# A change to a kernel

A Trainium2 kernel in Tile. Each change is traced through the code before it is run; then its result is given, and at the end why.

## The inputs

From the reference program:

~~~python
D_MODEL = 1024
BATCH = 1
SEQ = 256
DEPTH = 1
D_MIX = D_MODEL
ATT_HEADS = 8
HEAD_DIM = 64
D_ATT = ATT_HEADS * HEAD_DIM
D_CONV = D_MIX - D_ATT
DILATED_PATTERNS = ((128, 1), (512, 4), (2048, 16))
ROPE_THETA = 500000.0
ROT_DIM = HEAD_DIM // 4
CONV_WIDTH = 31
N_MEM = 256
XATT_HEADS = 4
XATT_HEAD_DIM = D_MODEL // XATT_HEADS
D_FF = 4 * D_MODEL
D_IN = 3 * D_ATT + 2 * D_CONV
EPS = 1e-6
NEG_INF = -1e30
DEPTH_2 = 2
D_MIX_2 = D_MODEL
DN_HEADS = 6
DN_WIDTH = DN_HEADS * HEAD_DIM
FX_HEADS = 6
FX_WIDTH = FX_HEADS * HEAD_DIM
POOL_GROUPS = 4
POOL_WIDTH = D_MIX_2 - DN_WIDTH - FX_WIDTH
POOL_GROUP_DIM = POOL_WIDTH // POOL_GROUPS
POOL_WINDOWS = (2, 4, 8, 16)
CONV_WIDTH_2 = 4
DN_CHUNK = 64
FX_BLOCK = 128
D_FF_2 = 2816
N_EXPERTS = 8
TOP_K = 2
D_FF_EXPERT = 1536
N_DENSE = (DEPTH_2 + 1) // 2
N_MOE = DEPTH_2 // 2
N_IN = 4 * DN_WIDTH + 2 * DN_HEADS + 3 * FX_WIDTH + FX_HEADS + POOL_WIDTH
F32 = jnp.float32
_drawn_inputs = setup_inputs
def setup_inputs(seed=0):
    out = dict(first_inputs(seed))
    for name, value in second_inputs(seed + 1).items():
        if name != "x":
            out[name + "_2"] = value
    return out
def setup_inputs(seed=0):
    import zlib
    import numpy as np
    out = dict(_drawn_inputs(seed))
    spreads = {}
    factors = {'norm_mix_g': 3.899,
     'conv_ln_g': 3.298,
     'conv_ln_b': 3.757,
     'norm_x_g': 8.0,
     'norm_mem_g': 8.0,
     'dn_onorm_2': 2.81,
     'fx_qnorm_2': 4.902,
     'fx_knorm_2': 7.517,
     'norm_mlp_g': 3.104}
    for name, (base, spread) in spreads.items():
        noise = np.random.default_rng([zlib.crc32(name.encode()), seed]).standard_normal(out[name].shape)
        drawn = base * np.exp(spread * noise) if base else spread * noise
        out[name] = __import__('jax').numpy.asarray(drawn.astype(out[name].dtype))
    for name, factor in factors.items():
        out[name] = (out[name] * factor).astype(out[name].dtype)
    return out
~~~

## The kernel

This version passes the check below. Parts that the changes do not touch are left out, as marked.

~~~python
import math
import numpy as np
import concourse.bass as bass
import concourse.tile as tile
from concourse import mybir
F32 = mybir.dt.float32
F32R = mybir.dt.float32r
I32 = mybir.dt.int32
AF = mybir.ActivationFunctionType
ALU = mybir.AluOpType
AX = mybir.AxisListType
PSUM = bass.MemoryType.PSUM
P = 128
T = 256
D = 1024
KD = D // P
NH1 = 8
HD = 64
NF1 = 32
XH = 4
NH2 = 6
NP2 = NH2 // 2
DF2 = 2816
NF2 = DF2 // P
NE = 8
DFE = 1536
NFE = DFE // P
CW = 31
EPS = 1e-6
BIG = 1e30
BLK = 8
def _sections():
    secs = []
    def stat(sec, name, idx, nts, nk, korder=None):
        secs.append((sec, [(name, idx, k, [(c * P, P)]) for c in nts for k in (korder or range(nk))]))
    def mov(sec, name, idx, c0, n, width, nk):
        secs.append((sec, [(name, idx, k, [(c0 + j * width, width)]) for j in range(n) for k in range(nk)]))
# ... lines 38 to 53 left out
        for n, cnt in (("dk", 3), ("fq", 3), ("fk", 3), ("dq", 3), ("dv", 3), ("dz", 3)):
# ... lines 55 to 68 left out
    blocks, where, total = [], {}, 0
# ... lines 70 to 82 left out
        where[sec] = lst
# ... lines 84 to 95 left out
        dst = flat[o:o + wd * P].reshape(P, wd)
        c = 0
        for name, idx, k, segs in b:
# ... lines 99 to 104 left out
def _fm(v):
    return np.ascontiguousarray(v.reshape(-1, P).T)
def _bc(v):
    return np.broadcast_to(v.reshape(1, -1), (P, v.size))
def _param_cols():
    cols = [("mixg", 8), ("xg", 8), ("memg", 8), ("mlpg", 8), ("fing", 8),
            ("cb", 4), ("clg", 4), ("clb", 4), ("cw", 4 * CW)]
    for l in range(2):
        cols += [(f"n1{l}", 8), (f"n2{l}", 8), (f"dc{l}", 36), (f"on{l}", 1), (f"fq{l}", 1), (f"fk{l}", 1),
                 (f"ps{l}", 2), (f"pw{l}", 128), (f"dt{l}", 6), (f"al{l}", 6), (f"fb{l}", 6)]
    cols += [("rt", 64), ("n2b", D)]
    off, o = {}, 0
    for n, w in cols:
        off[n] = (o, w)
        o += w
    return off, o
# ... lines 121 to 123 left out
    def put(name, v):
        o, w = off[name]
        a[:, o:o + w] = v
# ... lines 127 to 148 left out
    put("n2b", _bc(inp["norm2_2"][1]))
    return a
NC1 = 1536
NBR = 18 + 768
def _const_cols():
    cols = [("qc", 256), ("qs", 256), ("kc", 256), ("ks", 256), ("lm", 512), ("id", 128), ("tri", 256), ("dm", 128),
            ("tu", 128), ("su", 128), ("io", 256), ("md", 128), ("mt", 128), ("eye", 256), ("rc", 512), ("lt", 64)]
    cols += [("br", 18 + 768)]
    off, o = {}, 0
    for n, w in cols:
        off[n] = (o, w)
        o += w
    return off, o
def _consts():
    off, n = _const_cols()
    a = np.zeros((P, n), np.float32)
    def put(name, v):
        o, w = off[name]
        a[:, o:o + w] = v
# ... lines 168 to 174 left out
    c[:half], c[half:2 * half] = cos, cos
    s[:half], s[half:2 * half] = -sin, sin
    c, s = np.concatenate([c, c]), np.concatenate([s, s])
    put("qc", c * HD ** -0.5)
    put("qs", s * HD ** -0.5)
    put("kc", c)
    put("ks", s)
    i = np.arange(T)[:, None]
    j = np.arange(T)[None, :]
    d = np.abs(i - j)
    cnt = np.zeros((T, T))
    for window, dil in ((128, 1), (512, 4), (2048, 16)):
        cnt += (d % dil == 0) & (d // dil <= window // (2 * dil))
    lm = np.where(cnt > 0, np.log(np.maximum(cnt, 1)), -BIG)
    put("lm", lm.reshape(2, P, T).transpose(1, 0, 2).reshape(P, 2 * T))
    r = np.arange(P)[:, None]
    q = np.arange(P)[None, :]
# ... lines 192 to 198 left out
    put("mt", (r // 32 == q // 32) & (r // 16 < q // 16))
    put("eye", np.broadcast_to(np.eye(16).reshape(1, 256), (P, 256)))
    one = np.zeros((P, 18))
    sel = np.zeros((P, 6, P))
    for part in (0, 32):
        one[part:part + 18] = np.eye(18)
        for cc in range(3):
            for jj in range(2):
                sel[part + 2 * cc + jj, cc, 64 * jj:64 * jj + 64] = 1
                sel[part + 6 + 2 * cc + jj, 3 + cc, 64 * jj:64 * jj + 64] = 1
    put("br", np.concatenate([one, sel.reshape(P, 768)], 1))
    rc = np.zeros((P, 2, T))
    for g, w in enumerate((2, 4, 8, 16)):
        rc[64 * (g % 2):64 * (g % 2) + 64, g // 2] = 1.0 / np.minimum(np.arange(1, T + 1), w)
# ... lines 213 to 216 left out
class _Stream:
    def __init__(self, nc, dram, raws, hi, lo, piece=1024):
        _, self.where, self.info, _ = _plan()
        self.nc, self.dram, self.raws, self.pools, self.piece = nc, dram, raws, (hi, lo), piece
        self.n, self.tiles, self.tag = 0, {}, ""
    def load(self, b):
# ... lines 223 to 226 left out
        raw = ring.tile([P, BLK * P], F32, tag="raw", name=f"raw{self.tag}{b}")
        hi = self.pools[0].tile([P, BLK * P], F32R, tag="whi", name=f"whi{self.tag}{b}")
        lo = self.pools[1].tile([P, BLK * P], F32R, tag="wlo", name=f"wlo{self.tag}{b}")
# ... lines 230 to 234 left out
        self.tiles[b] = (hi, lo)
    def take(self, sec):
        for b, o, w in self.where[sec]:
            if b not in self.tiles:
                self.load(b)
            hi, lo = self.tiles[b]
            yield hi[:, o:o + w], lo[:, o:o + w]
def emit(tc, xT, memT, wts, params, consts, out, tap=None):
    nc = tc.nc
    from contextlib import ExitStack
    es = ExitStack()
    def pool(name, bufs=1, space=None, st=None):
        kw = {} if space is None else {"space": space}
        return (st or es).enter_context(tc.tile_pool(name=name, bufs=bufs, **kw))
    cp = pool("cp")
# ... lines 250 to 253 left out
    psD = pool("psD", 3, PSUM)
    psF = pool("psF", 2, PSUM)
    uid = [0]
    def nm(s):
        uid[0] += 1
        return f"{s}_{uid[0]}"
    def tl(p, shape, tag, dt=F32, bufs=None):
        kw = {} if bufs is None else {"bufs": bufs}
        return p.tile(shape, dt, tag=tag, name=nm(tag), **kw)
    def bank(which=None):
        return tl(which or psD, [P, 512], "bank")
    V, S, G, PE = nc.vector, nc.scalar, nc.gpsimd, nc.tensor
    def mm(o, l, r, start=True, stop=True, **kw):
        PE.matmul(o, l, r, start=start, stop=stop, **kw)
    sets = {"E": "exp_and_others", "L": "natural_log_exp_and_others", "S": "silu_and_others"}
# ... lines 269 to 271 left out
    def act_set(new):
        if acts["set"] == new:
            return
        pre = S.preload_act_table_set(sets[new]).ins
        for name in acts["used"]:
            tc.add_manual_dep(pre, name, order, reason="table set")
        acts.update(set=new, pre=pre, used=[])
    def actv(o, i, func, **kw):
        need = serves.get(func)
        if need and (acts["set"] or "-") not in need:
            act_set(need[-1])
        ins = S.activation(o, i, func, **kw).ins
        if need and not acts.get("off"):
            tc.add_manual_dep(ins, acts["pre"].name, order, reason="table set")
            acts["used"].append(ins.name)
    def tt(o, a, b, op, eng=None):
        (eng or V).tensor_tensor(out=o, in0=a, in1=b, op=op)
    def stt(o, a, s, b, op0, op1):
        V.scalar_tensor_tensor(out=o, in0=a, scalar=s, in1=b, op0=op0, op1=op1)
    def ttr(o, a, b, op0, op1, init, acc):
        V.tensor_tensor_reduce(out=o, in0=a, in1=b, op0=op0, op1=op1, scale=1.0, scalar=init, accum_out=acc)
    poff, pn = _param_cols()
    coff, cn = _const_cols()
    pn -= D
    pm = cp.tile([P, pn], F32, name="pm")
    cn -= NBR
    cs = cp.tile([P, cn - NC1], F32, name="cs")
    br = cp.tile([64, NBR], F32R, name="br")
    cs1 = [None]
    def pr(name, a=0, n=None):
        o, w = poff[name]
        return pm[:, o + a:o + (w if n is None else a + n)]
    def cst(name, a=0, n=None):
        o, w = coff[name]
        buf = cs1[0] if o < NC1 else cs
        o -= 0 if o < NC1 else NC1
        return buf[:, o + a:o + (w if n is None else a + n)]
    W = _Stream(nc, wts, [wraw], whi, wlo)
# ... lines 310 to 319 left out
    ones = cp.tile([P, P], F32, name="ones")
    G.memset(ones, 1.0)
    bones = cp.tile([P, P], F32, name="bones")
# ... lines 323 to 325 left out
    pz = [cp.tile([P, 4, P], F32, name=f"pz{c}") for c in range(3)]
    for t in pz:
        G.memset(t, 0.0)
    eps = cp.tile([P, 1], F32, name="eps")
    G.memset(eps, EPS)
    ln8 = cp.tile([P, 1], F32, name="ln8")
    G.memset(ln8, -math.log(8.0))
    ident = cst("id")
    def split(src, hi, lo):
        S.copy(hi, src)
        tt(lo, src, hi.bitcast(F32), ALU.subtract)
    def rsqrt_from(ps, scale, n, tag="rs", bias=None, bufs=3):
        w = tl(sm, [P, n], "lnt" if n == T else "lns")
        actv(w, ps, AF.Ln, bias=eps, scale=scale)
        r = tl(sm, [P, n], tag, bufs=bufs)
        actv(r, w, AF.Exp, bias=0.0 if bias is None else bias, scale=-0.5)
        return r
    def to_cols(r):
        ps = bank(psF)
        for t in range(2):
            PE.transpose(ps[:, t * P:(t + 1) * P], r[:, t * P:(t + 1) * P], ident)
        c = tl(sm, [P, 2], "rcol", bufs=2)
        V.tensor_copy(c, ps[:, 0:T:P])
        return c
    class Norm:
        def __init__(self, g, pe=False):
            self.g, self.pe = g, bank(psF) if pe else None
            self.hi, self.lo, self.acc = [None] * KD, [None] * KD, None
        def chunk(self, c, src, extra=None):
# ... lines 355 to 367 left out
            else:
                a = tl(sm, [P, T], "sqa", bufs=2)
                tt(a, self.acc, sq, ALU.add)
                self.acc = a
        def finish(self, cols=False):
            ps = self.pe
            if ps is None:
                ps = bank(psF)
                mm(ps[:, :T], ones, self.acc)
            self.rstd = rsqrt_from(ps[:, :T], 1.0 / D, T, "rstd", bufs=2)
        def cols(self):
            self.rcol = to_cols(self.rstd)
        def col(self, t):
            return self.rcol[:, t:t + 1]
    def dense_s(sec, hi, lo, nk, evac, nts, hook=None, it=None):
        it = it or W.take(sec)
        for nt in nts:
            ps = bank(psA)[:, :T]
            for k in range(nk):
                wh, wl = next(it)
                mm(ps, wh, hi[k], k == 0, False)
                mm(ps, wh, lo[k], False, False)
                mm(ps, wl, hi[k], False, k == nk - 1)
            evac(nt, ps)
            if hook:
                hook()
        return it
    def dense_m(sec, hi, lo, nk, width, evac, n, hook=None):
# ... lines 396 to 409 left out
    def mids(p, n):
        return ([tl(p, [P, T], f"mhi{c}", F32R) for c in range(n)],
                [tl(p, [P, T], f"mlo{c}", F32R) for c in range(n)])
# ... lines 413 to 415 left out
    with ExitStack() as st:
        at = pool("b1", 1, st=st)
        cs1[0] = at.tile([P, NC1], F32, name="cs1")
# ... lines 419 to 427 left out
        def ev_ag(nt, ps):
            c = nt // 2
            if nt % 2 == 0:
                a = tl(at, [P, T], "ahalf", bufs=2)
                stt(a, ps, 0.5, n1.rstd, ALU.mult, ALU.mult)
                ahalf[c] = a
            else:
                g = tl(at, [P, T], "gate", bufs=2)
                tt(g, ps, n1.rstd, ALU.mult)
                th = tl(at, [P, T], "gth", bufs=2)
                actv(th, g, AF.Tanh, scale=0.5)
                stt(upad[c][:, 15:15 + T], th, 1.0, ahalf[c], ALU.add, ALU.mult)
        dense_s("ag", n1.hi, n1.lo, KD, ev_ag, range(8))
        nc.sync.dma_start(out=cs1[0], in_=consts[:, :NC1])
        nc.sync.dma_start(out=cs, in_=consts[:, NC1:cn])
        brf = at.tile([64, NBR], F32, name="brf")
        nc.sync.dma_start(out=brf, in_=consts[:64, cn:])
        G.tensor_copy(br, brf)
        act_set("L")
        cacc = [tl(at, [P, T], f"cacc{c}") for c in range(4)]
        def conv_steps():
            for c in range(4):
                a = cacc[c]
                for i in range(CW):
                    wcol = pr("cw", c * CW + i, 1)
                    src = upad[c][:, i:i + T]
                    if i == 0:
                        S.activation(a, src, AF.Identity, bias=pr("cb", c, 1), scale=wcol)
                    else:
                        stt(a, src, wcol, a, ALU.mult, ALU.add)
                    yield
        conv = conv_steps()
        def conv_hook(n=5):
            for _ in range(n):
                if next(conv, "end") == "end":
                    return
        n1.cols()
        vtok = [tl(at, [P, 512], f"vtok{t}") for t in range(2)]
        def ev_v(j, t, ps):
            S.activation(vtok[t], ps, AF.Copy, scale=n1.col(t))
# ... lines 468 to 485 left out
        def att_pair(c):
            po = bank(psF)
            pts = []
            for j in range(2):
# ... lines 490 to 493 left out
                p = tl(at, [P, 2, T], "prob", bufs=3)
                mx = tl(at, [P, 4], "mx", bufs=4)
                for q in range(2):
                    ttr(p[:, q, :], ps[:, q * T:(q + 1) * T], cst("lm", q * T, T), ALU.add, ALU.max, -BIG, mx[:, q:q + 1])
                V.tensor_scalar_mul(mx[:, 0:2], mx[:, 0:2], -1.0)
                for q in range(2):
                    actv(p[:, q, :], p[:, q, :], AF.Exp, bias=mx[:, q:q + 1], accum_out=mx[:, 2 + q:3 + q])
                V.reciprocal(mx[:, 2:4], mx[:, 2:4])
                for q in range(2):
                    S.activation(p[:, q, :], p[:, q, :], AF.Copy, scale=mx[:, 2 + q:3 + q])
                pt_ps = bank()
                for kt_ in range(2):
# ... lines 506 to 529 left out
        def ev_xk(nt, ps):
            tt(xk[nt], ps, nmem.rstd, ALU.mult)
        def ev_xv(j, t, ps):
            S.activation(xv[t][:, j * 512:(j + 1) * 512], ps, AF.Copy, scale=nmem.col(t))
# ... lines 534 to 536 left out
        ps = bank()
# ... lines 538 to 546 left out
        ps = bank()
# ... lines 548 to 561 left out
    def residual_dense(sec, hi, lo, nk, norm):
        def ev(nt, ps):
            tt(h[nt], ps, h[nt], ALU.add)
            if norm is not None:
                norm.chunk(nt, h[nt])
        dense_s(sec, hi, lo, nk, ev, range(8))
# ... lines 568 to 574 left out
        at = pool("b1x", 1, st=st)
        xq = [tl(at, [P, T], f"xq{c}") for c in range(8)]
        mhi, mlo = mids(at, 8)
        def ev_xq(nt, ps):
            tt(xq[nt], ps, nx.rstd, ALU.mult)
        itq = W.take("xq")
        for hd in range(XH):
# ... lines 582 to 615 left out
    gg = cp.tile([P, 8], F32, name="gg")
    tt(gg, pr("fing"), pr("n10"), ALU.mult)
    with ExitStack() as st:
        at = pool("b1m", 1, st=st)
# ... lines 620 to 623 left out
        def ev_up(nt, ps):
            r = tl(at, [P, T], "relu", bufs=2)
            S.activation(r, ps, AF.Relu)
            v = tl(at, [P, T], "relu2", bufs=2)
            tt(v, r, r, ALU.mult)
            split(v, uhi[nt], ulo[nt])
# ... lines 630 to 648 left out
    ps = bank()
# ... lines 650 to 653 left out
    rx = rsqrt_from(fr2, 1.0 / D, T)
    rfin = nfin.rstd
    rin = tl(sm, [P, T], "rin", bufs=1)
    tt(rin, rx, rfin, ALU.mult)
    for c in range(KD):
        stt(h[c], h[c], pr("fing", c, 1), rfin, ALU.mult, ALU.mult)
    if tap and tap("x1", h):
        return es.close()
    nrm = nfin
    nrm.rstd = rin
    nrm.cols()
    def mixer(l, norm2):
        s = str(l)
        hi, lo, rstd = nrm.hi, nrm.lo, nrm.rstd
        with ExitStack() as st:
            dn = pool("dn" + s, 1, st=st)
            dr = pool("dr" + s, 1, bass.MemoryType.DRAM, st=st)
            dd = dr.tile([12, P * 129], F32, name="dd" + s)
            dz = dr.tile([96, 256], F32, name="dz" + s)
            mhi, mlo = [None] * 8, [None] * 8
            def mid(c, th, tlo):
                mhi[c] = tl(dn, [P, T], th, F32R)
                mlo[c] = tl(dn, [P, T], tlo, F32R)
                return mhi[c], mlo[c]
            def t2(tag, shape=None, dt=F32, bufs=1):
                return tl(dn, shape or [P, T], tag, dt, bufs)
            abf = t2("cva", bufs=2)
            def ev_abf(nt, ps):
                tt(abf, ps, rstd, ALU.mult)
# ... lines 683 to 688 left out
            ncv = [0]
            def conv_silu(ci, ps, dst):
                y = ypads[ncv[0] % 2]
                ncv[0] += 1
                tt(y[:, 3:], ps, rstd, ALU.mult)
                a = t2("cva", bufs=2)
                S.activation(a, y[:, 0:T], AF.Copy, scale=cwh[:, 4 * ci:4 * ci + 1])
                for i in range(1, 4):
                    stt(a, y[:, i:i + T], cwh[:, 4 * ci + i:4 * ci + i + 1], a, ALU.mult, ALU.add)
                th = t2("cvt", bufs=2)
                actv(th, a, AF.Tanh)
                stt(dst, v3(th), 1.0, v3(a), ALU.add, ALU.mult)
            v3 = lambda a: a.rearrange("p (n t) -> p n t", n=2)
            def rn_of(src, scale, psp, tag, bias=None):
                sq = t2(tag, bufs=2)
                S.activation(sq if len(src.shape) == 2 else v3(sq), src, AF.Square)
                ps = bank(psp)
                mm(ps[:, :T], bones, sq)
                return rsqrt_from(ps[:, :T], scale, T, "rs", bias)
# ... lines 708 to 716 left out
            def b3(ap, n=6):
                return ap.unsqueeze(1).to_broadcast([P, 2, n])
            xa = t2("ga0", [P, 2, 12])
            rt = t2("rt", [P, 2, 18])
            rhl = t2("rhl", [P, 2, 64])
            G.memset(rhl, 0.0)
            tt(xa[:, :, 0:6], pt[:, :, 0:6], b3(pr("dt" + s)), ALU.add)
            stt(xa[:, :, 6:12], pt[:, :, 64:70], -1.0, b3(pr("fb" + s)), ALU.mult, ALU.subtract)
            eb = t2("geb", [P, 2, 6])
            actv(eb, pt[:, :, 32:38], AF.Exp, scale=-1.0)
# ... lines 727 to 753 left out
            kdf = t2("kdf", [P, 6])
            tt(kdf, ps[:, 24:30], rt[:, 0, 6:12], ALU.subtract)
            actv(kdf, kdf, AF.Exp)
            rhi = rhl[:, :, 0:18]
            S.copy(rhi.bitcast(F32R), rt)
            tt(rhl[:, :, 32:50].bitcast(F32R), rt, rhi, ALU.subtract)
            ps = bank()
            for t in range(2):
                PE.transpose(ps[:64, t * P:(t + 1) * P], rhl[:, t, :], ident)
            rows = t2("rows", [64, T], F32R)
            V.tensor_copy(rows, ps[:64, :T])
            def spread(o, i):
                mm(o, br[:, i:i + 1].to_broadcast([64, P]), rows)
            for c in range(3):
                rn = rn_of(kT[c], 1.0, psD, "l2s")
                tt(kT[c], kT[c], rn, ALU.mult)
                ps = bank()
                mm(ps[:, :T], br[:, 18 + c * P:18 + (c + 1) * P], rows)
                tt(kbq[c][:, :, 0, :], v3(kT[c]), v3(ps[:, :T]), ALU.mult)
            b4 = lambda a, n=4: a.unsqueeze(1).to_broadcast([P, n, P])
            g4 = lambda a: a.rearrange("p (n i) -> p n i", n=4)
            fl = lambda a: a.rearrange("p n i -> p (n i)")
            qk = [t2(f"qk{c}", [P, 4, P]) for c in range(3)]
            Xs, Xts, As = [], [], []
            sub = t2("pws", [96, 16, 16], bufs=2)
            def products(dst, c, a, dec):
                for j in range(2):
                    hs = slice(64 * j, 64 * j + 64)
                    ps = bank()
                    for n in range(2):
                        mm(ps[:, n * P:(n + 1) * P], kT[c][hs, n * P:(n + 1) * P], kbq[c][hs, n, a, :])
                    tt(dst[:, 2 * j:2 * j + 2], v3(ps[:, :T]), dec[:, 2 * j:2 * j + 2], ALU.mult)
            for c in range(3):
                psg = bank()
# ... lines 788 to 798 left out
                for i in range(4):
                    PE.transpose(ps[:, i * P:(i + 1) * P], At[:, i, :], ident)
                A = t2(f"A{c}", [P, 4, P])
                S.copy(A, g4(ps))
                nc.scalar.dma_start(out=bass.AP(dd.tensor, dd.offset + 4 * c * P * 129, [[P, P], [P * 129, 4], [1, P]]), in_=At)
                nc.scalar.dma_start(out=sub[32 * c:32 * c + 32],
                                    in_=bass.AP(dd.tensor, dd.offset + 4 * c * P * 129, [[16 * 129, 32], [P, 16], [1, 16]]))
                As.append(A)
            z = t2("cva", [96, 16, 16], bufs=2)
            V.tensor_copy(z, cst("eye")[:96].rearrange("p (c r) -> p c r", c=16))
            w = t2("pws", [96, 16, 16], bufs=2)
            for r in range(1, 16):
                stt(w[:, :r, :r], z[:, :r, :r], -1.0, sub[:, :r, r].unsqueeze(1).to_broadcast([96, r, r]), ALU.mult, ALU.mult)
                V.tensor_reduce(out=z[:, :r, r:r + 1], in_=w[:, :r, :r], axis=AX.X, op=ALU.add)
            nc.scalar.dma_start(out=dz, in_=z.rearrange("p c r -> p (c r)"))
            zc = t2("cvt", [P, 12, 16], bufs=2)
            nc.scalar.dma_start(out=zc, in_=bass.AP(dz.tensor, dz.offset, [[16, P], [2048, 12], [1, 16]]))
            for c in range(3):
                X = t2(f"X{c}", [P, 4, P])
                Xt = t2(f"Xt{c}", [P, 4, P])
# ... lines 819 to 852 left out
            for c in range(3):
# ... lines 854 to 860 left out
                for i in range(4):
                    mm(ps[:64, i * HD:(i + 1) * HD], X[:64, i, :64], p64[:64, i, :])
                S.activation(Xt[:64, :, 64:], ps[:64, :T].rearrange("p (n i) -> p n i", n=4), AF.Copy, scale=-1.0)
            qn = [t2(f"fqn{c}") for c in range(3)]
            kn = [t2(f"fkn{c}") for c in range(3)]
            def ev_f(dst, g, bias):
                def ev(nt, ps):
                    tt(dst[nt], ps, rstd, ALU.mult)
                    rn = rn_of(dst[nt], 1.0 / HD, psF, "l2s", bias)
                    stt(dst[nt], dst[nt], pr(g + s), rn, ALU.mult, ALU.mult)
                return ev
            dense_s("fq" + s, hi, lo, KD, ev_f(qn, "fq", ln8), range(3))
            dense_s("fk" + s, hi, lo, KD, ev_f(kn, "fk", None), range(3))
            act_set("E")
            dense_s("dq" + s, hi, lo, KD, lambda nt, ps: conv_silu(nt, ps, kbq[nt][:, :, 1, :]), range(3))
            vT = [t2(f"vT{c}") for c in range(3)]
            dense_s("dv" + s, hi, lo, KD, lambda nt, ps: conv_silu(6 + nt, ps, v3(vT[nt])), range(3))
            zs = [t2(f"z{c}") for c in range(3)]
            def ev_z(nt, ps):
                z = zs[nt]
                stt(z, ps, 0.5, rstd, ALU.mult, ALU.mult)
                th = t2("cvt", bufs=2)
                actv(th, z, AF.Tanh)
                stt(z, th, 1.0, z, ALU.add, ALU.mult)
            dense_s("dz" + s, hi, lo, KD, ev_z, range(3))
            fv = [t2(f"fv{t}", [P, 384]) for t in range(2)]
            def ev_fv(j, t, ps):
                S.activation(fv[t], ps, AF.Copy, scale=nrm.col(t))
            dense_m("fv" + s, hi, lo, KD, 384, ev_fv, 1)
            act_set("L")
            for c in range(3):
                q = kbq[c][:, :, 1, :]
                rn = rn_of(q, 1.0, psD, "l2s")
                stt(q, q, 0.125, v3(rn), ALU.mult, ALU.mult)
                products(qk[c], c, 1, qk[c])
            for c in range(3):
                psc = bank(psF)
                for j in range(2):
                    spread(psc[:, j * T:(j + 1) * T], 12 + 2 * c + j)
                cms = []
                for j in range(2):
                    hd = 2 * c + j
                    cm = t2("cm", [P, 384], bufs=2)
                    stt(cm[:, 0:P], psc[:, j * T:j * T + P], rt[:, 0, 12 + hd:13 + hd], cst("tri", P, P), ALU.subtract, ALU.add)
                    stt(cm[:, P:], psc[:, j * T:(j + 1) * T], rt[:, 1, 12 + hd:13 + hd], cst("tri"), ALU.subtract, ALU.add)
                    cms.append(cm)
                pts = []
                for j in range(2):
                    hd, hs = 2 * c + j, slice(64 * j, 64 * j + 64)
                    ps = bank(psF)
                    mm(ps[:, 0:P], qn[c][hs, 0:P], kn[c][hs, 0:P])
                    mm(ps[:, P:P + T], qn[c][hs, P:T], kn[c][hs, :])
                    cm = cms[j]
                    p = t2("fp", [P, 384], bufs=2)
                    mx = t2("fmx", [P, 4], bufs=4)
                    segs = (slice(0, P), slice(P, P + T))
                    for q in range(2):
                        ttr(p[:, segs[q]], ps[:, segs[q]], cm[:, segs[q]], ALU.subtract, ALU.max, -BIG, mx[:, q:q + 1])
                    V.tensor_scalar_mul(mx[:, 0:2], mx[:, 0:2], -1.0)
                    for q in range(2):
                        actv(p[:, segs[q]], p[:, segs[q]], AF.Exp, bias=mx[:, q:q + 1], accum_out=mx[:, 2 + q:3 + q])
                    V.reciprocal(mx[:, 2:4], mx[:, 2:4])
                    for q in range(2):
                        V.tensor_scalar_mul(p[:, segs[q]], p[:, segs[q]], mx[:, 2 + q:3 + q])
                    pt_ps = bank(psF)
                    for i in range(3):
                        PE.transpose(pt_ps[:, i * P:(i + 1) * P], p[:, i * P:(i + 1) * P], ident)
                    pt_ = t2("fpt", [P, 384], bufs=2)
                    S.copy(pt_, pt_ps[:, :384])
                    pts.append(pt_)
                po = bank(psF)
                for j in range(2):
                    hs = slice(64 * j, 64 * j + 64)
                    vs = slice(c * P + 64 * j, c * P + 64 * j + 64)
                    mm(po[hs, 0:T], fv[0][:, vs], pts[j][:, 0:T], True, False)
                    mm(po[hs, P:T], fv[1][:, vs], pts[j][:, T:384], False, True)
                split(po[:, :T], *mid(3 + c, f"fqn{c}", f"fkn{c}"))
            vb = [t2(f"vb{n}", [P, 6, HD]) for n in range(2)]
            b64 = lambda a: a.unsqueeze(2).to_broadcast([P, 6, HD])
            h6 = lambda a: a[:, :384].rearrange("p (h d) -> p h d", h=6)
            for n in range(2):
                ps = bank()
                for c in range(3):
                    PE.transpose(ps[:, c * P:(c + 1) * P], vT[c][:, n * P:(n + 1) * P], ident)
                tt(vb[n], h6(ps), b64(rt[:, n, 0:6]), ALU.mult)
            ps = bank()
            for c in range(3):
                PE.transpose(ps[:, c * P:(c + 1) * P], kT[c][:, 0:P], ident)
            kd = t2("kd", [P, 6, HD])
            tt(kd, h6(ps), b64(kdf), ALU.mult)
            ps = bank()
            for c in range(3):
                mm(ps[:, c * P:(c + 1) * P], br[:, 18 + (3 + c) * P:18 + (4 + c) * P], rows[:, P:])
            eg = t2("eg", [P, 3, P])
            actv(eg, ps[:, :384].rearrange("p (c i) -> p c i", c=3), AF.Exp)
            kbe = t2("X1", [P, 3, P])
            qd = t2("X2", [P, 3, P])
# ... lines 958 to 983 left out
            for c in range(3):
                ps = bank()
                for j in range(2):
                    hd, hs = 2 * c + j, slice(64 * j, 64 * j + 64)
                    mm(ps[hs, :P], vn0[:, hd, :], qk[c][:, 2 * j, :])
                    mm(ps[hs, P:T], vn1[:, hd, :], qk[c][:, 2 * j + 1, :], True, False)
                    mm(ps[hs, P:T], st_[hs, c, :], qd[hs, c, :], False, True)
                S.copy(ot[c], ps[:, :T])
            def ev_pl(nt, ps):
                x = t2("px", [P, T + 16], bufs=2)
                G.memset(x[:, 0:16], 0.0)
                tt(x[:, 16:], ps, rstd, ALU.mult)
                ws = t2("pws", bufs=2)
                a = x
                for lvl in range(4):
                    d = 1 << lvl
                    b = t2(f"pa{lvl % 2}", [P, T + 16])
                    G.memset(b[:, 0:16], 0.0)
                    tt(b[:, 16:], a[:, 16:], a[:, 16 - d:16 - d + T], ALU.add)
                    a = b
                    if lvl // 2 == nt:
                        g = slice(64 * (lvl % 2), 64 * (lvl % 2) + 64)
                        tt(ws[g], a[g, 16:], cst("rc", nt * T, T)[g], ALU.mult)
                    if lvl == 2 * nt + 1:
                        break
                tt(ws, ws, x[:, 16:], ALU.subtract)
                ps = bank(psF)
                for j in range(2):
                    hs = slice(64 * j, 64 * j + 64)
                    mm(ps[hs, :T], pr("pw" + s, nt * HD, HD)[hs], ws[hs])
                y = t2("pws", bufs=2)
                V.tensor_scalar_mul(y, ps[:, :T], pr("ps" + s, nt, 1))
                split(y, *mid(6 + nt, f"mh{nt}", f"ml{nt}"))
            dense_s("pl" + s, hi, lo, KD, ev_pl, range(2))
            for c in range(3):
                rn = rn_of(ot[c], 1.0 / HD, psD, "l2s")
                stt(ot[c], ot[c], pr("on" + s), rn, ALU.mult, ALU.mult)
                tt(ot[c], ot[c], zs[c], ALU.mult)
                split(ot[c], *mid(c, f"kT{c}", f"kbq{c}"))
            if l:
                norm2.n2b = [t2("w4", [P, 512], bufs=4) for _ in range(2)]
                for i in range(2):
                    nc.sync.dma_start(out=norm2.n2b[i], in_=params[:, pn + 512 * i:pn + 512 * (i + 1)])
            residual_dense("wo" + s, mhi, mlo, KD, norm2)
    nrm2 = Norm(lambda c: pr("n20", c, 1))
    mixer(0, nrm2)
    nrm = nrm2
    nrm.finish()
    if tap and tap("x2", h):
        return es.close()
    with ExitStack() as st:
        at = pool("ff", 1, st=st)
# ... lines 1036 to 1038 left out
        def ev_gu(nt, ps):
            c = nt // 2
            if nt % 2 == 0:
                g = tl(at, [P, T], "fg", bufs=2)
                tt(g, ps, nrm.rstd, ALU.mult)
                actv(g, g, AF.Silu)
                tt(g, g, nrm.rstd, ALU.mult, G)
                gs[c] = g
            else:
                u = tl(at, [P, T], "fu", bufs=2)
                tt(u, ps, gs[c], ALU.mult)
                split(u, uhi[c], ulo[c])
# ... lines 1051 to 1060 left out
        def __init__(self):
            self.lg, self.acc = None, None
# ... lines 1063 to 1092 left out
    def t3(tag, shape, dt=F32, bufs=1):
        return tl(mo, shape, tag, dt, bufs)
# ... lines 1095 to 1100 left out
    ps = bank(psF)
# ... lines 1102 to 1116 left out
    V.tensor_reduce(out=rank, in_=cmpa, axis=AX.X, op=ALU.add)
    selr = t3("sel", [P, 2, NE], F32R)
    V.tensor_single_scalar(selr, rank, 1.5, op=ALU.is_lt)
    sel = selr.bitcast(F32)
    ps = bank(psF)
# ... lines 1122 to 1129 left out
    V.tensor_reduce(out=cmax, in_=ps[:, 2 * NE:3 * NE], axis=AX.X, op=ALU.max)
# ... lines 1131 to 1141 left out
    V.tensor_reduce(out=rm[:, 0:2], in_=lgt, axis=AX.X, op=ALU.max)
# ... lines 1143 to 1145 left out
    V.tensor_reduce(out=rm[:, 2:4], in_=lgt, axis=AX.X, op=ALU.add)
# ... lines 1147 to 1150 left out
    V.tensor_reduce(out=rm[:, 0:2], in_=gate, axis=AX.X, op=ALU.add)
# ... lines 1152 to 1154 left out
    def t3(tag, shape, dt=F32, bufs=1):
        return tl(mo2, shape, tag, dt, bufs)
    W.raws = [wraw, pool("mraw", 3)]
    def experts(s0, tg):
        W.tiles, W.tag = {}, tg
# ... lines 1160 to 1229 left out
def _arrays(inputs):
    inp = {k: np.asarray(v) for k, v in inputs.items()}
    fmx = lambda a: np.ascontiguousarray(a[0].T.reshape(KD, P, T).transpose(1, 0, 2).reshape(P, KD * T))
    return {"in_x_dram": fmx(inp["x"]), "in_mem_dram": fmx(inp["mem"]), "in_w_dram": _pack_weights(inp),
            "in_p_dram": _pack_params(inp), "in_c_dram": _consts()}
def kernel(**inputs):
    import concourse.bacc as bacc
    from concourse.bass_utils import run_bass_kernel_spmd
    arrays = _arrays(inputs)
    nc = bacc.Bacc("TRN2", target_bir_lowering=False, num_devices=1)
    args = [nc.dram_tensor(n, a.shape, mybir.dt.from_np(a.dtype), kind="ExternalInput").ap() for n, a in arrays.items()]
    o = nc.dram_tensor("out_0_dram", (T, D), F32, kind="ExternalOutput").ap()
    with tile.TileContext(nc) as tc:
        emit(tc, *args, o)
    r = run_bass_kernel_spmd(nc, [arrays], core_ids=[0])
    return r.results[0]["out_0_dram"].reshape(1, T, D)
~~~

## The check

Each version is built for the chip and then run in the instruction-level simulator with its race detector on. The run must end, and the outputs must be finite and agree with the reference within bounds. A version can fail by a data race, a semaphore race, a deadlock, NaN or inf, wrong values, a read of memory that it has not written, or a refusal by the build. The simulator fills memory that was never written with NaN and refuses most reads of bytes that still belong to an earlier tile. Tile gives a tile its slot at its first write; tiles of one tag take their slots in the order in which the code first writes them, while other ready work may be reordered; a deadlock over slots is found when the kernel is built.

## Change 1, to the kernel above

~~~diff
--- before.py
+++ after.py
@@ -149,11 +149,11 @@
     put("n2b", _bc(inp["norm2_2"][1]))
     return a
 NC1 = 1536
-NBR = 18 + 768
+NBR = 18 + 768 + 18
 def _const_cols():
     cols = [("qc", 256), ("qs", 256), ("kc", 256), ("ks", 256), ("lm", 512), ("id", 128), ("tri", 256), ("dm", 128),
             ("tu", 128), ("su", 128), ("io", 256), ("md", 128), ("mt", 128), ("eye", 256), ("rc", 512), ("lt", 64)]
-    cols += [("br", 18 + 768)]
+    cols += [("br", NBR)]
     off, o = {}, 0
     for n, w in cols:
         off[n] = (o, w)
@@ -175,8 +175,8 @@
     c[:half], c[half:2 * half] = cos, cos
     s[:half], s[half:2 * half] = -sin, sin
     c, s = np.concatenate([c, c]), np.concatenate([s, s])
-    put("qc", c * HD ** -0.5)
-    put("qs", s * HD ** -0.5)
+    put("qc", -c * HD ** -0.5)
+    put("qs", -s * HD ** -0.5)
     put("kc", c)
     put("ks", s)
     i = np.arange(T)[:, None]
@@ -185,7 +185,7 @@
     cnt = np.zeros((T, T))
     for window, dil in ((128, 1), (512, 4), (2048, 16)):
         cnt += (d % dil == 0) & (d // dil <= window // (2 * dil))
-    lm = np.where(cnt > 0, np.log(np.maximum(cnt, 1)), -BIG)
+    lm = np.where(cnt > 0, -np.log(np.maximum(cnt, 1)), BIG)
     put("lm", lm.reshape(2, P, T).transpose(1, 0, 2).reshape(P, 2 * T))
     r = np.arange(P)[:, None]
     q = np.arange(P)[None, :]
@@ -206,7 +206,7 @@
             for jj in range(2):
                 sel[part + 2 * cc + jj, cc, 64 * jj:64 * jj + 64] = 1
                 sel[part + 6 + 2 * cc + jj, 3 + cc, 64 * jj:64 * jj + 64] = 1
-    put("br", np.concatenate([one, sel.reshape(P, 768)], 1))
+    put("br", np.concatenate([one, sel.reshape(P, 768), -one], 1))
     rc = np.zeros((P, 2, T))
     for g, w in enumerate((2, 4, 8, 16)):
         rc[64 * (g % 2):64 * (g % 2) + 64, g // 2] = 1.0 / np.minimum(np.arange(1, T + 1), w)
@@ -494,10 +494,9 @@
                 p = tl(at, [P, 2, T], "prob", bufs=3)
                 mx = tl(at, [P, 4], "mx", bufs=4)
                 for q in range(2):
-                    ttr(p[:, q, :], ps[:, q * T:(q + 1) * T], cst("lm", q * T, T), ALU.add, ALU.max, -BIG, mx[:, q:q + 1])
-                V.tensor_scalar_mul(mx[:, 0:2], mx[:, 0:2], -1.0)
+                    ttr(p[:, q, :], ps[:, q * T:(q + 1) * T], cst("lm", q * T, T), ALU.add, ALU.min, BIG, mx[:, q:q + 1])
                 for q in range(2):
-                    actv(p[:, q, :], p[:, q, :], AF.Exp, bias=mx[:, q:q + 1], accum_out=mx[:, 2 + q:3 + q])
+                    actv(p[:, q, :], p[:, q, :], AF.Exp, bias=mx[:, q:q + 1], scale=-1.0, accum_out=mx[:, 2 + q:3 + q])
                 V.reciprocal(mx[:, 2:4], mx[:, 2:4])
                 for q in range(2):
                     S.activation(p[:, q, :], p[:, q, :], AF.Copy, scale=mx[:, 2 + q:3 + q])
@@ -655,14 +654,13 @@
     rfin = nfin.rstd
     rin = tl(sm, [P, T], "rin", bufs=1)
     tt(rin, rx, rfin, ALU.mult)
-    for c in range(KD):
-        stt(h[c], h[c], pr("fing", c, 1), rfin, ALU.mult, ALU.mult)
-    if tap and tap("x1", h):
-        return es.close()
+    def scale_h():
+        for c in range(KD):
+            stt(h[c], h[c], pr("fing", c, 1), rfin, ALU.mult, ALU.mult)
     nrm = nfin
     nrm.rstd = rin
     nrm.cols()
-    def mixer(l, norm2):
+    def mixer(l, norm2, before_out=None):
         s = str(l)
         hi, lo, rstd = nrm.hi, nrm.lo, nrm.rstd
         with ExitStack() as st:
@@ -776,10 +774,10 @@
             qk = [t2(f"qk{c}", [P, 4, P]) for c in range(3)]
             Xs, Xts, As = [], [], []
             sub = t2("pws", [96, 16, 16], bufs=2)
-            def products(dst, c, a, dec):
+            def products(dst, c, a, dec, psp=psD):
                 for j in range(2):
                     hs = slice(64 * j, 64 * j + 64)
-                    ps = bank()
+                    ps = bank(psp)
                     for n in range(2):
                         mm(ps[:, n * P:(n + 1) * P], kT[c][hs, n * P:(n + 1) * P], kbq[c][hs, n, a, :])
                     tt(dst[:, 2 * j:2 * j + 2], v3(ps[:, :T]), dec[:, 2 * j:2 * j + 2], ALU.mult)
@@ -800,19 +798,19 @@
                     PE.transpose(ps[:, i * P:(i + 1) * P], At[:, i, :], ident)
                 A = t2(f"A{c}", [P, 4, P])
                 S.copy(A, g4(ps))
-                nc.scalar.dma_start(out=bass.AP(dd.tensor, dd.offset + 4 * c * P * 129, [[P, P], [P * 129, 4], [1, P]]), in_=At)
-                nc.scalar.dma_start(out=sub[32 * c:32 * c + 32],
+                nc.sync.dma_start(out=bass.AP(dd.tensor, dd.offset + 4 * c * P * 129, [[P, P], [P * 129, 4], [1, P]]), in_=At)
+                nc.sync.dma_start(out=sub[32 * c:32 * c + 32],
                                     in_=bass.AP(dd.tensor, dd.offset + 4 * c * P * 129, [[16 * 129, 32], [P, 16], [1, 16]]))
                 As.append(A)
-            z = t2("cva", [96, 16, 16], bufs=2)
+            z = t2("z16", [96, 16, 16])
             V.tensor_copy(z, cst("eye")[:96].rearrange("p (c r) -> p c r", c=16))
             w = t2("pws", [96, 16, 16], bufs=2)
             for r in range(1, 16):
                 stt(w[:, :r, :r], z[:, :r, :r], -1.0, sub[:, :r, r].unsqueeze(1).to_broadcast([96, r, r]), ALU.mult, ALU.mult)
                 V.tensor_reduce(out=z[:, :r, r:r + 1], in_=w[:, :r, :r], axis=AX.X, op=ALU.add)
-            nc.scalar.dma_start(out=dz, in_=z.rearrange("p c r -> p (c r)"))
-            zc = t2("cvt", [P, 12, 16], bufs=2)
-            nc.scalar.dma_start(out=zc, in_=bass.AP(dz.tensor, dz.offset, [[16, P], [2048, 12], [1, 16]]))
+            nc.sync.dma_start(out=dz, in_=z.rearrange("p c r -> p (c r)"))
+            zc = t2("zc", [P, 12, 16])
+            nc.sync.dma_start(out=zc, in_=bass.AP(dz.tensor, dz.offset, [[16, P], [2048, 12], [1, 16]]))
             for c in range(3):
                 X = t2(f"X{c}", [P, 4, P])
                 Xt = t2(f"Xt{c}", [P, 4, P])
@@ -863,14 +861,14 @@
                 S.activation(Xt[:64, :, 64:], ps[:64, :T].rearrange("p (n i) -> p n i", n=4), AF.Copy, scale=-1.0)
             qn = [t2(f"fqn{c}") for c in range(3)]
             kn = [t2(f"fkn{c}") for c in range(3)]
-            def ev_f(dst, g, bias):
+            def ev_f(dst, g, bias, sign):
                 def ev(nt, ps):
-                    tt(dst[nt], ps, rstd, ALU.mult)
+                    stt(dst[nt], ps, sign, rstd, ALU.mult, ALU.mult)
                     rn = rn_of(dst[nt], 1.0 / HD, psF, "l2s", bias)
                     stt(dst[nt], dst[nt], pr(g + s), rn, ALU.mult, ALU.mult)
                 return ev
-            dense_s("fq" + s, hi, lo, KD, ev_f(qn, "fq", ln8), range(3))
-            dense_s("fk" + s, hi, lo, KD, ev_f(kn, "fk", None), range(3))
+            dense_s("fq" + s, hi, lo, KD, ev_f(qn, "fq", ln8, -1.0), range(3))
+            dense_s("fk" + s, hi, lo, KD, ev_f(kn, "fk", None, 1.0), range(3))
             act_set("E")
             dense_s("dq" + s, hi, lo, KD, lambda nt, ps: conv_silu(nt, ps, kbq[nt][:, :, 1, :]), range(3))
             vT = [t2(f"vT{c}") for c in range(3)]
@@ -890,65 +888,23 @@
             act_set("L")
             for c in range(3):
                 q = kbq[c][:, :, 1, :]
-                rn = rn_of(q, 1.0, psD, "l2s")
+                rn = rn_of(q, 1.0, psF, "l2s")
                 stt(q, q, 0.125, v3(rn), ALU.mult, ALU.mult)
-                products(qk[c], c, 1, qk[c])
-            for c in range(3):
-                psc = bank(psF)
-                for j in range(2):
-                    spread(psc[:, j * T:(j + 1) * T], 12 + 2 * c + j)
-                cms = []
-                for j in range(2):
-                    hd = 2 * c + j
-                    cm = t2("cm", [P, 384], bufs=2)
-                    stt(cm[:, 0:P], psc[:, j * T:j * T + P], rt[:, 0, 12 + hd:13 + hd], cst("tri", P, P), ALU.subtract, ALU.add)
-                    stt(cm[:, P:], psc[:, j * T:(j + 1) * T], rt[:, 1, 12 + hd:13 + hd], cst("tri"), ALU.subtract, ALU.add)
-                    cms.append(cm)
-                pts = []
-                for j in range(2):
-                    hd, hs = 2 * c + j, slice(64 * j, 64 * j + 64)
-                    ps = bank(psF)
-                    mm(ps[:, 0:P], qn[c][hs, 0:P], kn[c][hs, 0:P])
-                    mm(ps[:, P:P + T], qn[c][hs, P:T], kn[c][hs, :])
-                    cm = cms[j]
-                    p = t2("fp", [P, 384], bufs=2)
-                    mx = t2("fmx", [P, 4], bufs=4)
-                    segs = (slice(0, P), slice(P, P + T))
-                    for q in range(2):
-                        ttr(p[:, segs[q]], ps[:, segs[q]], cm[:, segs[q]], ALU.subtract, ALU.max, -BIG, mx[:, q:q + 1])
-                    V.tensor_scalar_mul(mx[:, 0:2], mx[:, 0:2], -1.0)
-                    for q in range(2):
-                        actv(p[:, segs[q]], p[:, segs[q]], AF.Exp, bias=mx[:, q:q + 1], accum_out=mx[:, 2 + q:3 + q])
-                    V.reciprocal(mx[:, 2:4], mx[:, 2:4])
-                    for q in range(2):
-                        V.tensor_scalar_mul(p[:, segs[q]], p[:, segs[q]], mx[:, 2 + q:3 + q])
-                    pt_ps = bank(psF)
-                    for i in range(3):
-                        PE.transpose(pt_ps[:, i * P:(i + 1) * P], p[:, i * P:(i + 1) * P], ident)
-                    pt_ = t2("fpt", [P, 384], bufs=2)
-                    S.copy(pt_, pt_ps[:, :384])
-                    pts.append(pt_)
-                po = bank(psF)
-                for j in range(2):
-                    hs = slice(64 * j, 64 * j + 64)
-                    vs = slice(c * P + 64 * j, c * P + 64 * j + 64)
-                    mm(po[hs, 0:T], fv[0][:, vs], pts[j][:, 0:T], True, False)
-                    mm(po[hs, P:T], fv[1][:, vs], pts[j][:, T:384], False, True)
-                split(po[:, :T], *mid(3 + c, f"fqn{c}", f"fkn{c}"))
+                products(qk[c], c, 1, qk[c], psF)
             vb = [t2(f"vb{n}", [P, 6, HD]) for n in range(2)]
             b64 = lambda a: a.unsqueeze(2).to_broadcast([P, 6, HD])
             h6 = lambda a: a[:, :384].rearrange("p (h d) -> p h d", h=6)
             for n in range(2):
-                ps = bank()
+                ps = bank(psF)
                 for c in range(3):
                     PE.transpose(ps[:, c * P:(c + 1) * P], vT[c][:, n * P:(n + 1) * P], ident)
                 tt(vb[n], h6(ps), b64(rt[:, n, 0:6]), ALU.mult)
-            ps = bank()
+            ps = bank(psF)
             for c in range(3):
                 PE.transpose(ps[:, c * P:(c + 1) * P], kT[c][:, 0:P], ident)
             kd = t2("kd", [P, 6, HD])
             tt(kd, h6(ps), b64(kdf), ALU.mult)
-            ps = bank()
+            ps = bank(psF)
             for c in range(3):
                 mm(ps[:, c * P:(c + 1) * P], br[:, 18 + (3 + c) * P:18 + (4 + c) * P], rows[:, P:])
             eg = t2("eg", [P, 3, P])
@@ -989,6 +945,48 @@
                     mm(ps[hs, P:T], vn1[:, hd, :], qk[c][:, 2 * j + 1, :], True, False)
                     mm(ps[hs, P:T], st_[hs, c, :], qd[hs, c, :], False, True)
                 S.copy(ot[c], ps[:, :T])
+            segs = (slice(0, P), slice(P, P + T))
+            fps, fpts = {}, {}
+            def fx_scores(hd):
+                c, hs = hd // 2, slice(64 * (hd % 2), 64 * (hd % 2) + 64)
+                one, neg = br[:, 12 + hd:13 + hd], br[:, 798 + hd:799 + hd]
+                ps = bank(psF)
+                for q, sg in enumerate(segs):
+                    n = (q + 1) * P
+                    mm(ps[:, sg], qn[c][hs, q * P:n], kn[c][hs, :n], True, False)
+                    mm(ps[:, sg], rows[:, q * P:n], neg.to_broadcast([64, n]), False, False)
+                    mm(ps[:, sg], one.to_broadcast([64, P]), rows[:, :n], False, True)
+                p = t2("fp", [P, 384], bufs=3)
+                mx = t2("fmx", [P, 4], bufs=4)
+                for q, sg in enumerate(segs):
+                    ttr(p[:, sg], ps[:, sg], cst("tri", P - q * P, P + q * P), ALU.add, ALU.min, BIG, mx[:, q:q + 1])
+                for q, sg in enumerate(segs):
+                    actv(p[:, sg], p[:, sg], AF.Exp, bias=mx[:, q:q + 1], scale=-1.0, accum_out=mx[:, 2 + q:3 + q])
+                V.reciprocal(mx[:, 2:4], mx[:, 2:4])
+                V.tensor_scalar_mul(p[:, segs[0]], p[:, segs[0]], mx[:, 2:3])
+                S.activation(p[:, segs[1]], p[:, segs[1]], AF.Copy, scale=mx[:, 3:4])
+                fps[hd] = p
+            def fx_turn(hd):
+                ps = bank(psF)
+                for i in range(3):
+                    PE.transpose(ps[:, i * P:(i + 1) * P], fps[hd][:, i * P:(i + 1) * P], ident)
+                fpts[hd] = t2("fpt", [P, 384], bufs=3)
+                S.copy(fpts[hd], ps[:, :384])
+            def fx_out(c):
+                po = bank(psF)
+                for j in range(2):
+                    hs = slice(64 * j, 64 * j + 64)
+                    vs = slice(c * P + 64 * j, c * P + 64 * j + 64)
+                    mm(po[hs, 0:T], fv[0][:, vs], fpts[2 * c + j][:, 0:T], True, False)
+                    mm(po[hs, P:T], fv[1][:, vs], fpts[2 * c + j][:, T:384], False, True)
+                split(po[:, :T], *mid(3 + c, f"fqn{c}", f"fkn{c}"))
+            fx_scores(0)
+            for hd in range(6):
+                if hd < 5:
+                    fx_scores(hd + 1)
+                fx_turn(hd)
+                if hd % 2:
+                    fx_out(hd // 2)
             def ev_pl(nt, ps):
                 x = t2("px", [P, T + 16], bufs=2)
                 G.memset(x[:, 0:16], 0.0)
@@ -1020,13 +1018,15 @@
                 stt(ot[c], ot[c], pr("on" + s), rn, ALU.mult, ALU.mult)
                 tt(ot[c], ot[c], zs[c], ALU.mult)
                 split(ot[c], *mid(c, f"kT{c}", f"kbq{c}"))
+            if before_out:
+                before_out()
             if l:
                 norm2.n2b = [t2("w4", [P, 512], bufs=4) for _ in range(2)]
                 for i in range(2):
                     nc.sync.dma_start(out=norm2.n2b[i], in_=params[:, pn + 512 * i:pn + 512 * (i + 1)])
             residual_dense("wo" + s, mhi, mlo, KD, norm2)
     nrm2 = Norm(lambda c: pr("n20", c, 1))
-    mixer(0, nrm2)
+    mixer(0, nrm2, scale_h)
     nrm = nrm2
     nrm.finish()
     if tap and tap("x2", h):
~~~

### Trace

1. The hunks, in order.
- `NBR` grows to 804: `br`, `brf` and the const column "br" widen by 18, filled with `-one`.
- "qc", "qs" and "lm" are negated; the mask value becomes `+BIG`.
- `att_pair`: min-reduce seeded with `BIG`, negation of `mx` removed, `Exp` gets `scale=-1.0`.
- The scaling of `h[c]` moves into `scale_h`, called before `residual_dense` in `mixer(0, ...)`.
- `products` takes a PSUM pool.
- Four DMAs on `dd`, `sub`, `dz`, `zc` move to `nc.sync`; `z` and `zc` get own tags "z16", "zc".
- `ev_f`: `qn` negated through `stt`.
- dq norm, `products`, and the `vb`, `kd`, `eg` banks move to psF (2 slots).
- The fx block is rewritten after the `ot` loop; "cm" goes, "fp" and "fpt" get 3 slots.

2. Constants. `pn`/`cn` logic: `cn -= NBR`, `brf` loads `consts[:64, cn:]`, 804 columns, equal to 18+768+18. `-one` starts at column 786, so `798 + hd` is 786 + 12 + hd, matching `one = br[:, 12 + hd]`; the last, hd=5, is column 803, inside the tile. `G.tensor_copy(br, brf)` writes all of it in block 1.

3. First attention. With q negated, `ps` is -S and `p` = -(S + lm_old). Its minimum m is -max. `Exp(-p + m)` = exp(S + lm - max), as before; masked entries give exp(-1e30) = 0. `ev_qk` is left out, so the use of "qc"/"qs" there is not checked; the printed part agrees in sign.

4. `scale_h`. Does anything read `h` between the old place and the new? The printed mixer lines use `nrm.hi`, `nrm.lo`, `rstd`; `h[nt]` first appears in `residual_dense`, after `before_out()`. The elided mixer lines are not judged.

5. DMA queue moves. The chain `At` → `dd` → `sub`, `z` → `dz` → `zc` runs through pool tiles whose dependencies Tile tracks; the access patterns are unchanged and none casts. The Trainium skill, DMA: Bandwidth & Descriptors, states that SP and ACT both issue HWDGE copies and that a shared queue gives no order between dependent DMAs, so the old order never came from the queue and the move removes none.

6. psF slots. Banks in the moved loops are written and read out one after another. In the fx loop the order is scores 0, scores 1, turn 0, scores 2, turn 1, out 0, and so on; each bank is released by the `ttr`, `S.copy` or `split` of its own function. "fp": scores 3 takes the slot of `fps[0]`, whose reader `fx_turn(0)` comes earlier. "fpt": turn 3 reuses the slot of turn 0, read by `fx_out(0)`. `mid(3 + c, "fqn{c}", ...)` waits for `qn[c]`; at hd=1 `fx_out(0)` follows scores 0 and 1, at hd=5 `fx_out(2)` follows scores 5. No cycle forms.

7. Fx arithmetic. Old exponent: S - (c_k - c_q + tri), from `psc - rt` plus "tri", with `rows` row 12+hd as c. New `ps`: -S, plus `rows[:, q*P:n]` against `neg` giving -c_q per partition, plus `one` against `rows[:, :n]` giving +c_k per column. Adding "tri" gives -S - c_q + c_k + tri, the negative of the old value. The slices are `cst("tri", 128, 128)` for q=0 and `cst("tri", 0, 256)` for q=1, as before. `rn_of` squares, so the sign of `qn` does not reach the norm. The algebra holds.

8. Written-bits in `fx_scores`. Group q=0 (columns 0:128) ends before the `start=True` of q=1 clears the bank's bits; the data stays. Each group writes all 128 partitions. The groups do not interleave, so this is sound.

9. Row tiles inside one group. Does a group mix row tiles in one bank? For hd=0, `qn[0][0:64]` and `rows` (64 partitions from 0) all sit at array rows 0 to 63. For hd=1, `hs` is 64:128: `mm(ps[:, sg], qn[c][hs, q * P:n], kn[c][hs, :n], True, False)` runs at row position 64, and the next instruction, `mm(ps[:, sg], rows[:, q * P:n], neg.to_broadcast([64, n]), False, False)`, at row position 0, into the same columns of the same bank. Then q=1 starts at row 64 again straight after a row-0 matmul. The same happens at hd=3 and 5, in both layers. The Trainium skill, PSUM — Partial Sum Buffer, states that different row tiles must not access one bank at the same time, that software must synchronise them, and that two such writes to one bank and quadrant raise the collision error. Tile gives two TensorE instructions queue order only, which does not cover different row tiles; in-order start and end still allow overlap. No line puts a wait between these matmuls.

10. Does the old code contradict this? `products` takes a new bank per `j`, and the old fx block took one bank per head with one row tile each. The `ot` loop has `vn1` (128 rows) followed by `st_[hs]` (64 rows) in one bank: the rows overlap and the tile sizes differ, so it is not the case of two disjoint 64-row tiles. In `ev_pl` the two row tiles write `ps[hs]`, disjoint quadrants, whereas step 9's pair writes the same quadrants. The finding of step 9 stands as new: a PSUM bank conflict at hd=1.

11. Dtypes in the group. `rows` and `br` are both F32R, as in `spread`; `qn`, `kn` are F32. `rows` as the stationary operand and a step-0 moving operand are new; the Trainium skill does not say either is refused. This stays a possible build refusal, not shown.

12. SBUF per partition in `dn`. Added: "z16" 1024, "zc" 768, "fp" 1536, "fpt" 1536; removed "cm" 3072; net +1792 bytes. `br` and `brf` add 72 each. The total cannot be formed from the printed lines, so overflow is open but unsupported.

13. Weighing. Signs, indices, slots and written-bits close. A refusal over space or operand form would come first, yet no printed line establishes it. The unordered pair in step 9 is present on every schedule, first in `fx_scores(1)` of layer 0. The forecast is a failure by a PSUM bank conflict, a data race.

Verdict before the run: it fails with a data race (chance of passing: 30 in 100).

### Result

The version failed with a data race.

~~~text
PsumBankConflict: PSUM bank conflict (core 0): PE WRITE(bank_800_6516) and the earlier PE WRITE(bank_800_6516) both use PSUM bank 6, partitions 0-31, and nothing orders them: the earlier instruction is PE instruction #3686 and engine PE is only synchronized with PE instructions through #3675. PSUM collision: two Tensor Engine matmuls from different row tiles (stationary operands at SBUF partitions 64 and 0, tiling mode 64x128) write the same PSUM bank quadrant (partitions 0-127 and 0-127) without ordering. The PE array runs different row tiles of one tiling mode concurrently; on trn2 this is NRT error 1004 (PSUM_COLLISION) at 4 or more fp32 columns per matmul and silently wrong sums at 1-2 columns.
Prior Instruction I-6517 :  PE Matmult out=[dt.float32@bank_800_6516_set:[[512, 128], [1, 128]]] in=[dt.float32@fkn0_687_5672_set+16384:[[256, 64], [1, 128]], dt.float32@fqn0_684_5669_set+16384:[[256, 64], [1, 128]]] start_tensor_calc=True stop_tensor_calc=False tile_size=(64, 128) tile_position=(64, 0) 
Current Instruction I-6518 :  PE Matmult out=[dt.float32@bank_800_6516_set:[[512, 128], [1, 128]]] in=[dt.float32r@br_84_set+799:[[804, 64], [0, 128]], dt.float32r@rows_610_5360_set:[[256, 64], [1, 128]]] start_tensor_calc=False stop_tensor_calc=False tile_size=(64, 128) tile_position=(0, 0) 
~~~

## Trying a fix

Step 9 of the trace found it: in I-6517 `qn`/`kn` of head 1 sit at array row 64, while I-6518 puts `neg` and `rows` at row 0 of the same bank. Heads 3 and 5 repeat it. The repair must supply both bias operands on partitions 64 to 127 too.

~~~diff
--- before.py
+++ after.py
@@ -201,5 +201,5 @@
     one = np.zeros((P, 18))
     sel = np.zeros((P, 6, P))
-    for part in (0, 32):
+    for part in (0, 32, 64, 96):
         one[part:part + 18] = np.eye(18)
         for cc in range(3):
@@ -297,5 +297,6 @@
     cn -= NBR
     cs = cp.tile([P, cn - NC1], F32, name="cs")
-    br = cp.tile([64, NBR], F32R, name="br")
+    br2 = cp.tile([P, NBR], F32R, name="br")
+    br = br2[:64]
     cs1 = [None]
     def pr(name, a=0, n=None):
@@ -441,7 +442,7 @@
         nc.sync.dma_start(out=cs1[0], in_=consts[:, :NC1])
         nc.sync.dma_start(out=cs, in_=consts[:, NC1:cn])
-        brf = at.tile([64, NBR], F32, name="brf")
-        nc.sync.dma_start(out=brf, in_=consts[:64, cn:])
-        G.tensor_copy(br, brf)
+        brf = at.tile([P, NBR], F32, name="brf")
+        nc.sync.dma_start(out=brf, in_=consts[:, cn:])
+        G.tensor_copy(br2, brf)
         act_set("L")
         cacc = [tl(at, [P, T], f"cacc{c}") for c in range(4)]
@@ -759,6 +760,8 @@
             for t in range(2):
                 PE.transpose(ps[:64, t * P:(t + 1) * P], rhl[:, t, :], ident)
-            rows = t2("rows", [64, T], F32R)
-            V.tensor_copy(rows, ps[:64, :T])
+                mm(ps[64:, t * P:(t + 1) * P], rhl[:, t, :], ident)
+            rows2 = t2("rows", [P, T], F32R)
+            V.tensor_copy(rows2, ps[:, :T])
+            rows = rows2[:64]
             def spread(o, i):
                 mm(o, br[:, i:i + 1].to_broadcast([64, P]), rows)
@@ -950,11 +953,11 @@
             def fx_scores(hd):
                 c, hs = hd // 2, slice(64 * (hd % 2), 64 * (hd % 2) + 64)
-                one, neg = br[:, 12 + hd:13 + hd], br[:, 798 + hd:799 + hd]
+                one, neg = br2[hs, 12 + hd:13 + hd], br2[hs, 798 + hd:799 + hd]
                 ps = bank(psF)
                 for q, sg in enumerate(segs):
                     n = (q + 1) * P
                     mm(ps[:, sg], qn[c][hs, q * P:n], kn[c][hs, :n], True, False)
-                    mm(ps[:, sg], rows[:, q * P:n], neg.to_broadcast([64, n]), False, False)
-                    mm(ps[:, sg], one.to_broadcast([64, P]), rows[:, :n], False, True)
+                    mm(ps[:, sg], rows2[hs, q * P:n], neg.to_broadcast([64, n]), False, False)
+                    mm(ps[:, sg], one.to_broadcast([64, P]), rows2[hs, :n], False, True)
                 p = t2("fp", [P, 384], bufs=3)
                 mx = t2("fmx", [P, 4], bufs=4)
~~~

Every matmul of a head now uses the row tile given by `hs`, so one bank sees one row tile and queue order suffices. The views `br` and `rows` keep other uses at 64 partitions, and bytes per partition stay equal. The identity product fills `ps[64:]` in other quadrants than the transpose. Remaining risks are left-out uses of the two names, the SBUF total, and a later fault that this race hid. Chance of passing: 80 in 100.

The patched version passed the check.

The pass confirms that drawing `rows2` and `br2` from `hs` removes the reported conflict and exposes no later fault in the check; the patched version was not run on a chip. It cures the fault and gives up no part of the change. In the forecast, "Every matmul of a head" is too wide: it holds for the six in `fx_scores`, while `fx_turn` and `fx_out` contract over 128 partitions. "The repair must supply" is too strict as well: a wait between the two row tiles would also remove the race.

## Why change 1 failed

The rule stands in the Trainium skill, PSUM — Partial Sum Buffer: TensorE writes from different row tiles of one tiling mode must not meet unsynchronised in one bank and quadrant. Before the change each score bank of the fx block had writers from one `hs` only, and VectorE applied the decay term through `cm`. A chip would be harmed: the page reports error 1004 from four fp32 columns per matmul, and these write 128 or 256.

The trace in hindsight. Step 9 decided it. The doubts of steps 11 and 12 are settled for this check: the failing version already built and ran as far as the collision, and the patched version keeps the F32R operands with a step of 0, adds no bytes per partition and passes. The pass also supports the algebra of steps 3 and 7, and steps 3 and 4 where they rested on left-out lines (the use of "qc" and "qs", parts of `mixer`). Step 7 names only row 12+hd of `rows` as c; column 12+hd of `br` also has a one at row 44+hd, so c is the sum of the rows that hold its high and low parts, and the algebra stands. The conflicts at hd=3 and 5 follow from the code but are not in the message.

To carry over. When a change adds or moves matmuls with fewer than 128 contraction rows to an accumulation group or a shared PSUM bank, read the start partition of each one's operands for every loop index; writers of one bank and quadrant from different row tiles of one tiling mode can collide unless something beyond queue order, such as a wait, orders them.
